# A change to a kernel

A Trainium2 kernel in raw Bass. Each change is traced through the code before it is run; then its result is given, and at the end why.

## The inputs

From the reference program:

~~~python
D_MODEL = 1024
BATCH = 1
SEQ = 256
DEPTH = 2
GRID_W = 64
CTX_LEN = 256
N_MIXERS = 3
N_LAYERS_A = (DEPTH + 2) // N_MIXERS
N_LAYERS_B = (DEPTH + 1) // N_MIXERS
N_LAYERS_C = DEPTH // N_MIXERS
N_MOD = 6
HEAD_DIM = 64
N_HEADS = D_MODEL // (2 * HEAD_DIM)
V_HEAD_DIM = 2 * HEAD_DIM
Q_BLOCK = 128
ROPE_THETA = 10000.0
D_FF = 4 * D_MODEL
HYENA_EMB_DIM = 33
HYENA_FILTER_ORDER = 64
HYENA_SHORT_WIDTH = 3
HYENA_DECAY_TARGET = 1e-2
HYENA_FAST_DECAY_PCT = 0.3
HYENA_SLOW_DECAY_PCT = 1.5
CONV_WIDTH = 31
NORM_EPS = 1e-6
LN_EPS = 1e-5
DEPTH_2 = 1
MIX = D_MODEL // 2
GM_CHUNK = 128
GM_GROUPS = 4
GM_GW = MIX // GM_GROUPS
CONV_WIDTH_2 = 4
LRU_BLOCKS = 8
LRU_BW = MIX // LRU_BLOCKS
LRU_C = 8.0
N_HEADS_2 = 8
HEAD_DIM_2 = MIX // N_HEADS_2
N_KV = 2
HPG = N_HEADS_2 // N_KV
CMP_LEN = 32
CMP_STRIDE = 16
SLC_LEN = 64
SLC_TOPN = 8
WIN = 512
NSA_Q = N_HEADS_2 * HEAD_DIM_2
NSA_KV = N_KV * HEAD_DIM_2
POOL_WINDOWS = (2, 4, 8, 16)
POOL_GROUPS = len(POOL_WINDOWS)
EPS = 1e-6
def setup_inputs(seed=0):
    out = dict(first_inputs(seed))
    for name, value in second_inputs(seed + 1).items():
        if name != "x":
            out[name + "_2"] = value
    return out
def setup_inputs(seed=0):
    import zlib
    import numpy as np
    out = dict(_drawn_inputs(seed))
    spreads = {}
    factors = {'hy_b_short': 2.827,
     'hy_b_out': 29.431,
     'gm_norm_g_2': 32.541,
     'gm_b_2': 27.744,
     'lru_ba_2': 64.0,
     'lru_bx_2': 51.35,
     'cmp_pe_2': 59.614,
     'pool_scale_2': 22.033,
     'router_b_group_2': 56.104,
     'router_b_expert_2': 42.949,
     'final_norm_g_2': 8.366,
     'attn_subln': 3.244,
     'hy_b_in': 4.776,
     'conv_b_2': 6.045,
     'lru_wa_2': 3.603,
     'norm2_g_2': 8.0}
    for name, (base, spread) in spreads.items():
        noise = np.random.default_rng([zlib.crc32(name.encode()), seed]).standard_normal(out[name].shape)
        drawn = base * np.exp(spread * noise) if base else spread * noise
        out[name] = jnp.asarray(drawn.astype(out[name].dtype))
    for name, factor in factors.items():
        out[name] = (out[name] * factor).astype(out[name].dtype)
    return out
~~~

## The kernel

This version passes the check below. Parts that the changes do not touch are left out, as marked.

~~~python
from contextlib import ExitStack
import math
import numpy as np
import concourse.bass as bass
from concourse import mybir
F32 = mybir.dt.float32
F32R = mybir.dt.float32r
ACT = mybir.ActivationFunctionType
ALU = mybir.AluOpType
AX = mybir.AxisListType.X
P = 128
D = 1024
KT = D // P
T = 256
TT = T // P
DFF = 4096
HEADS = 8
RING = 3
CW = 2048
EXPERTS = 16
DE = 512
MIX = 512
MT = MIX // P
NCMP = 15
CMP_STRIDE, CMP_LEN = 16, 32
HD = 64
LAM_INIT = 0.8 - 0.6 * math.exp(0.0)
SCALE = HD ** -0.5
# ... lines 29 to 31 left out
POOL_WINDOWS = (2, 4, 8, 16)
# ... lines 33 to 61 left out
    gate = lambda e: [mat("moe_w_gate_2", (0, e), 256 * j) for j in range(2)]
# ... lines 63 to 68 left out
    after = {w: 1 for w in range(12)}
# ... lines 70 to 77 left out
        for _ in range(after.get(w, 0)):
# ... lines 79 to 83 left out
STREAM, AT, MODS = weight_stream()
N_CHUNKS = len(STREAM)
I_QKV, I_AO, I_MLP0, I_HY, I_HO, I_MLP1, I_PROJ, I_BR, I_WO, I_MOE = (AT[w] for w in (0, 12, 16, 48, 60, 64, 96, 112, 136, 140))
# ... lines 87 to 120 left out
NCONST_B = _at
# ... lines 122 to 132 left out
    first = (p % 32) < 16
# ... lines 134 to 136 left out
    inv = (f(10000.0) ** (-(np.arange(16, dtype=f)) / f(16))).astype(f)
# ... lines 138 to 147 left out
    for qt in range(2):
# ... lines 149 to 151 left out
    rec = np.stack([1.0 / np.minimum(t + 1, w) for w in POOL_WINDOWS]).astype(f)
# ... lines 153 to 169 left out
def program(nc, A, out, upto="all"):
# ... lines 171 to 177 left out
    def s(name):
        if name not in sems:
            sems[name] = stack.enter_context(nc.semaphore(name))
        return sems[name]
    def up(value, n=None, step=0):
        return value if n is None else n * step + value
# ... lines 184 to 196 left out
        before = 0
# ... lines 198 to 213 left out
    class Chain:
# ... lines 215 to 222 left out
        def enter(self, n, step):
            self.start, self.n, self.step = self.count, n, step
        def leave(self, turns):
            assert self.count == self.start + self.step, (self.count - self.start, self.step)
            self.count, self.n, self.step = self.start + self.step * turns, None, 0
    with stack:
        def alloc(where, name, shape, dt=F32):
            return where.enter_context(nc.sbuf_tensor(name, [P, *shape], dt))
        raw = alloc(stack, "raw", [RING, CW])
        macc = alloc(stack, "macc", [RING, 256])
        whi = alloc(stack, "whi", [RING, CW], F32R)
        wlo = alloc(stack, "wlo", [RING, CW], F32R)
# ... lines 235 to 238 left out
        sq = alloc(stack, "sq", [KT, T])
# ... lines 240 to 248 left out
        hdn = alloc(stack, "hdn", [T])
        ps = stack.enter_context(nc.psum_tensor("ps", [P, 8, 512], F32))
# ... lines 251 to 282 left out
        with ExitStack() as st:
            gm = alloc(st, "gm", [2, MT, T])
            gate = alloc(st, "gate", [MT, T])
            rec = alloc(st, "rec", [MT, T + 3])
            qn = alloc(st, "qn", [MT, T])
            ksw = alloc(st, "ksw", [2, T])
            vsw = alloc(st, "vsw", [TT, 256])
            xd = alloc(st, "xd", [MT, T + 16])
            yhi = alloc(st, "yhi", [4 * MT, T], F32R)
            with ExitStack() as st2:
                ylo = alloc(st2, "ylo", [4 * MT, T], F32R)
            w1c = alloc(st, "w1c", [2, CMP_LEN * HD])
            w2c = alloc(st, "w2c", [2, HD])
            conb = alloc(st, "conb", [NCONST_B])
            gmw = alloc(st, "gmw", [MT, P])
            gmb = alloc(st, "gmb", [MT, P])
            lruw = alloc(st, "lruw", [2, MT, P])
            poolw = alloc(st, "poolw", [MT, P])
            cpe = alloc(st, "cpe", [2, CMP_LEN])
            hidc = alloc(st, "hidc", [2, 16])
            kc = alloc(st, "kc", [16])
            vc = alloc(st, "vc", [P])
            gates = alloc(st, "gates", [TT, 24])
            lru = alloc(st, "lru", [12, MT])
            sm = alloc(st, "sm", [64])
        with ExitStack() as st:
            comb = alloc(st, "comb", [EXPERTS, T])
            sg = alloc(st, "sg", [DE // P, T])
            hmid = alloc(st, "hmid", [DE // P, T])
            ehi = alloc(st, "ehi", [DE // P, T], F32R)
            elo = alloc(st, "elo", [DE // P, T], F32R)
            wr = alloc(st, "wr", [KT, 20])
# ... lines 315 to 322 left out
        def pcol(name, a=0, k=None):
            c0, n = PCOL[name]
            return par[:, c0 + a:c0 + (a + k if k else n)]
# ... lines 326 to 328 left out
        ones, ident, rot = ccol("ones"), ccol("ident"), ccol("rot")
        def over_tiles(x, n):
            return x.unsqueeze(1).to_broadcast([P, n, x.shape[1]])
        def over_cols(x, w):
            return x.unsqueeze(2).to_broadcast([P, x.shape[1], w])
        def f32(x):
            return x.bitcast(F32)
        def mod_scale(layer, part, who):
            return modv[:, layer * 48 + part * 8:layer * 48 + part * 8 + 8, who]
        lamv = std[:]
        zfeat, fw1, fw2 = y[:, 0, :], y[:, 1, 0:HD], y[:, 1, HD:3 * HD].rearrange("p (a d) -> p a d", a=2)
        farg, frnd, fpar = y[:, 2, :], y[:, 3, :], y[:, 5, 0:4]
        decay = y[:].rearrange("p (t a) c -> p t (a c)", t=TT)
        tapf, tapb = sq[:, 0:4, :].rearrange("p (t a) c -> p t (a c)", t=TT), sq[:, 4:8, :].rearrange("p (t a) c -> p t (a c)", t=TT)
# ... lines 343 to 359 stand in the diff
            W = A["weights"]
            for dst, src in [(cvec[:], A["cvec"]), (con[:], A["const"]), (par[:], A["params"]),
                             (lamv, A["attn_lambda"].partition_broadcast(P))]:
                sp.dma_start(dst, src).then_inc(s("small_loaded"), 16)
            sp.dma_start(h[:], A["x"]).then_inc(s("x_loaded"), 16)
            for j in range(4):
                if j == 2:
                    sp.dma_start(ctx[:], A["ctx"]).then_inc(s("ctx_loaded"), 16)
                sp.dma_start(mstart[:, 2 * j:2 * j + 2, :], A["mod_start"][:, 2 * j:2 * j + 2, :]).then_inc(s(f"start_loaded{j}"), 16)
# ... lines 369 to 383 left out
        @block.gpsimd
        def _(pool):
            if on("hyena"):
                pool.wait_ge(s("chunk_used"), I_HY)
                for dst, src in [(fwo[0:HD, :], A["hy_filt_w_out"]), (dft[:], A["dft"]), (idft[:], A["idft"])]:
                    pool.dma_start(dst, src).then_inc(s("hyena_loaded"), 16)
            if on("mixer"):
                pool.wait_ge(s("chunk_used"), I_PROJ)
                for dst, src in [(cpe[:], A["cmp_pe"]), (conb[:], A["const_b"]), (gmw[:], A["gm_ws"]),
                                 (gmb[:].rearrange("p a b -> p (a b)"), A["gm_b"].partition_broadcast(P)), (poolw[:], A["pool_w"])]:
                    pool.dma_start(dst, src).then_inc(s("mixer_loaded"), 16)
                for dst, src in [(w1c[:], A["cmp_w1"]), (w2c[:], A["cmp_w2"])]:
                    pool.dma_start(dst, src).then_inc(s("cmp_loaded"), 16)
                for b in (lruw[:], rec[:, :, 0:3], xd[:, :, 0:16]):
                    ins = nc.gpsimd.memset(b, 0.0)
                ins.then_inc(s("lru_clear"), 1)
                pool.wait_ge(s("lru_clear"), 1)
                for w, name in enumerate(("lru_wa", "lru_wx")):
                    for o in range(2):
                        pool.dma_start(lruw[o * HD:(o + 1) * HD, w, :, o * HD:(o + 1) * HD], A[name][o]).then_inc(s("lru_loaded"), 16)
            if on("all"):
                pool.wait_ge(s("chunk_used"), I_MOE)
                for dst, src in [(wr[:], A["router_w"]), (rb[:], A["router_b"].partition_broadcast(P)), (order4[:], A["order4"])]:
                    pool.dma_start(dst, src).then_inc(s("router_loaded"), 16)
        @block.tensor
        def _(pe):
            mm = nc.tensor.matmul
            def three(o, w0, w1, x0, x1, first, last, **kw):
                mm(o, w0, x0, start=first, stop=False, **kw)
                mm(o, w1, x0, start=False, stop=False, **kw)
                return mm(o, w0, x1, start=False, stop=last, **kw)
            def three_rows(mm, o, a0, a1, w0, w1, first, last):
                mm(o, a0, w0, start=first, stop=False)
                mm(o, a0, w1, start=False, stop=False)
                return mm(o, a1, w0, start=False, stop=last)
            def weights_ready(i, n=None, step=0):
# ... lines 420 to 426 stand in the diff
                    for x_i, (x0, x1) in enumerate(xs):
                        o = bank_of(m, x_i)
                        for k in range(kts):
                            if x_wait and m == 0 and x_i == len(xs) - 1:
                                for c, part in cuts(x_wait, "lo"):
                                    if part.start == k:
                                        pe.wait_ge(*nth(x_wait, "lo", c + 1))
# ... lines 434 to 439 stand in the diff
                tt = 0
                for x0, x1 in xs:
                    for t0 in range(TT):
                        o = out_of(tt)
                        tt += 1
                        for k in range(KT):
# ... lines 446 to 451 left out
            def modulation(i, q, n=None, step=0, turn=0):
                pe.wait_ge(s("mod_drained"), up(q + 1, n, turn))
# ... lines 454 to 516 left out
            for i, g, q in items(I_QKV, I_ATT):
# ... lines 518 to 524 left out
                if g < 4:
                    ins = tiles(i, lambda m, x_i: ps[:, b + m, x_i * T:(x_i + 1) * T], [con_x, lat],
                                x_wait="x" if g == 0 else None)
# ... lines 528 to 536 left out
            def scores(u):
                hd, qt = divmod(u, 2)
# ... lines 539 to 581 left out
            def mlp(layer, tag, i0):
# ... lines 583 to 597 left out
                for i, g, q in items(*out_span(layer)):
# ... lines 599 to 607 left out
                    used(tiles(i, lambda m, _: ps[:, 2 * (m0 % 2) + m, 0:T], [(hid_hi, hid_lo)], k0=8 * kg,
                               first=kg == 0, last=kg == 3))
# ... lines 610 to 662 left out
            u_parts = (uhi, ulo)
# ... lines 664 to 682 left out
            def nsa_scores(u):
                j, g, qt = head(u)
# ... lines 685 to 691 left out
            def nsa_turn(u):
                j, g, qt = head(u)
# ... lines 694 to 701 left out
            def nsa_values(u):
                j, g, qt = head(u)
# ... lines 704 to 712 left out
                mm(o, vc[0:NCMP, g * HD:(g + 1) * HD], cmp_t[:, qt * 8 + g * 4 + j, :], start=False, stop=True).then_inc(s("nsa_out"), 1)
            if on("mixer"):
                sum_squares("mix_in", 5)
                for g in range(16):
                    i = I_PROJ + g
                    if g >= 4:
                        pe.wait_ge(s("proj_drained"), g - 3)
# ... lines 720 to 722 left out
                    elif g == 5:
                        ins = by_token(i, lambda tt: ps[:, g % 4, tt * 256:tt * 256 + 24], [u_parts], 24)
                    else:
                        ins = tiles(i, lambda m, _: ps[:, g % 4, m * T:(m + 1) * T], [u_parts], x_wait="mix_in" if g == 0 else None)
                    used(ins)
                    if g == 2:
# ... lines 729 to 795 stand in the diff
            if on("all"):
                sum_squares("moe_in", 5)
                pe.wait_ge(*nth("moe_in", "lo", 4))
                pe.wait_ge(s("router_lo"), 1)
                for t0 in range(TT):
                    for k in range(KT):
# ... lines 802 to 845 left out
        def _(act):
            fn = nc.scalar.activation
            def split(i, n=None, step=0):
                if i >= n_chunks and n is None or i in MODS:
                    return
                sl = i % RING
                act.wait_ge(s(f"raw_loaded{sl}"), up(16 * (i // RING + 1), n, 16 * step // RING))
                if i >= RING:
                    act.wait_ge(s("chunk_used"), up(i - RING + 1, n, step))
                fn(whi[:, sl, :], raw[:, sl, :], ACT.Copy).then_inc(s("hi_ready"), 1)
            def product(i, n=None, step=0):
                act.wait_ge(s("chunk_used"), up(i + 1, n, step))
# ... lines 858 to 917 left out
            def exps(u):
# ... lines 919 to 921 left out
                for p in range(2):
                    ins = fn(ebuf[:, u % 2, p, :], ps[:, 2 * (u % 2) + p, :], ACT.Exp, scale=SCALE,
                             bias=small[:, 4 * (u % 2) + p:4 * (u % 2) + p + 1],
# ... lines 925 to 967 left out
            def relu_squared(tag, g, c, n=None, step=0):
# ... lines 969 to 972 left out
                dst = hid_hi[:, 2 * c:2 * c + 2, :] if n is None else hid_hi[:, bass.ds(n * (2 * step) + 2 * c, 2), :]
                fn(dst, r, ACT.Square).then_inc(s("mlp_hid_hi"), 1)
            def mlp(layer, tag, i0, prev):
# ... lines 976 to 978 left out
                slots, turns, rest, body, _ = mlp_plan(layer)
# ... lines 980 to 1018 left out
            if on("hyena"):
# ... lines 1020 to 1024 left out
                for g in range(12):
# ... lines 1026 to 1030 left out
                    first = (16, 8, 0)[g // 4] + 2 * (g % 4)
# ... lines 1032 to 1050 left out
            def halves(m):
                return m.rearrange("p (m t) -> p m t", m=2)
            def head(u):
                return u // 4, (u // 2) % 2, u % 2
            def part(name, b, src):
                act.wait_ge(s(name + "_ready"), 1)
                fn(yhi[:, b:b + MT, :], src, ACT.Copy).then_inc(s(name + "_hi"), 1)
            if on("mixer"):
# ... lines 1059 to 1063 left out
                for g in range(16):
# ... lines 1065 to 1070 left out
                        act.sem_inc(s("proj_drained"), 1)
# ... lines 1072 to 1083 left out
                    elif g in (10, 11):
                        fn(xd[:, a, 16:16 + T], halves(src), ACT.Copy).then_inc(s("proj_drained"), 1)
                    elif g in (12, 13):
                        fn(vg[:, :, (g - 12) * 256:(g - 12) * 256 + 256], halves(src), ACT.Gelu_apprx_tanh).then_inc(s("proj_drained"), 1)
                    else:
                        fn(ug[:, a, :], halves(src), ACT.Gelu_apprx_tanh).then_inc(s("proj_drained"), 1)
                    split(I_PROJ + g + RING)
                    if g == 3:
                        act.wait_ge(s("cmp_hidden"), 1)
                        fn(hidc[:, :, 0:NCMP], ps[:, 4, 0:32].rearrange("p (c n) -> p c n", c=2)[:, :, 0:NCMP], ACT.Gelu_apprx_tanh)\
                            .then_inc(s("cmp_gelu"), 1)
                    if g == 5:
                        act.wait_ge(s("cmp_out"), 1)
                        fn(kc[:, 0:NCMP], ps[:, 5, 0:NCMP], ACT.Copy)
                        fn(vc[0:NCMP, :].rearrange("p (g d) -> p g d", g=2), ps[0:NCMP, 6:8, 0:HD], ACT.Copy).then_inc(s("cmp_stored"), 1)
                act.wait_ge(s("proj_drained"), 16)
                for n in range(TT):
# ... lines 1101 to 1130 stand in the diff
                        if u >= 2:
                            act.wait_ge(s("nsa_turned"), u - 1)
                        for b in range(2):
                            w = 4 * (u % 2) + b
                            ins = fn(nsa_e[:, u % 2, b, 0:(qt + 1) * P], ps[:, u % 2, b * T:b * T + (qt + 1) * P], ACT.Exp, scale=SCALE,
                                     bias=sm[:, 8 + w:9 + w], accum_out=sm[:, 16 + w:17 + w])
                        ins.then_inc(s("nsa_exps"), 1)
                    if 2 <= u <= 17:
# ... lines 1139 to 1141 left out
                        if v >= 2:
                            act.wait_ge(s("nsa_out"), v - 1)
                        fn(nsa_t[:, 2 * (v % 2):2 * (v % 2) + n // 2, :].rearrange("p a c -> p (a c)"), ps[:, 2 + v % 2, 0:n * P], ACT.Copy)\
                            .then_inc(s("nsa_copied"), 1)
                    if u >= 7 and (u - 3) % 4 == 0 or u == 19:
# ... lines 1147 to 1162 stand in the diff
                    split(I_WO + g + RING)
            if on("all"):
                next_squares("moe_in", "mixed")
                root("moe_in", 5)
                act.wait_ge(s("router_loaded"), 48)
                fn(wrhi[:], wr[:], ACT.Copy).then_inc(s("router_hi"), 1)
                high("moe_in", y, uhi)
                act.wait_ge(s("group_shifted"), 1)
                fn(ro[:, 2], ro[:, 1], ACT.Exp).then_inc(s("group_exp"), 1)
                act.wait_ge(s("top_gap"), 1)
                fn(ro[:, 12, :, 0:1], ro[:, 11, :, 0:1], ACT.Exp).then_inc(s("top_exp"), 1)
                def silu(i, j, n=None):
# ... lines 1175 to 1177 left out
                    fn(sg[:, 2 * j:2 * j + 2, :], halves(ps[:, j, :]), ACT.Silu).then_inc(s("moe_silu"), 1)
# ... lines 1179 to 1210 left out
        def _(dve):
            tt, ts, stt = nc.vector.tensor_tensor, nc.vector.tensor_scalar, nc.vector.scalar_tensor_tensor
            chain = Chain(dve, "dve_chain")
            def split(i, n=None, step=0):
                if i >= n_chunks and n is None:
                    return
                sl = i % RING
                if i in MODS:
                    weigh(i, n, step)
                    return
                dve.wait_ge(s("hi_ready"), up(weights_up_to(i), n, weights_up_to(i + step) - weights_up_to(i)))
                tt(wlo[:, sl, :], raw[:, sl, :], f32(whi[:, sl, :]), ALU.subtract).then_inc(s("lo_ready"), 1)
# ... lines 1223 to 1234 left out
            def modulation(i, q, n=None, step=0, turn=0):
                dve.wait_ge(s("chunk_used"), up(i + 1, n, step))
                t0 = START_TILES + 2 * q
                dst = slice(t0, t0 + 2) if n is None else bass.ds(n * (2 * turn) + t0, 2)
                b0 = PCOL["b_mod"][0]
                bias = par[:, b0 + t0:b0 + t0 + 2] if n is None else par[:, bass.ds(n * (2 * turn) + (b0 + t0), 2)]
# ... lines 1241 to 1456 left out
            if on("hyena"):
# ... lines 1458 to 1471 left out
                for half in range(2):
# ... lines 1473 to 1475 left out
                    vc, vs, hc, hs = ps[:, c:c + 2, :], ps[:, d:d + 2, :], spec[:, 0:2, a], spec[:, 2:4, a]
# ... lines 1477 to 1498 left out
            def halves(m):
                return m.rearrange("p (m t) -> p m t", m=2)
            def head(u):
                return u // 4, (u // 2) % 2, u % 2
            def low_part(name, b, src):
                dve.wait_ge(s(name + "_hi"), 1)
                tt(ylo[:, b:b + MT, :], src, f32(yhi[:, b:b + MT, :]), ALU.subtract).then_inc(s(name + "_lo"), 1)
# ... lines 1506 to 1545 left out
            if on("mixer"):
# ... lines 1547 to 1554 left out
                for g in range(16):
# ... lines 1556 to 1559 left out
                    if g == 8:
                        dve.wait_ge(s("proj_drained"), 8)
                        dve.wait_ge(s("lru_clear"), 1)
                        dve.wait_ge(s("cmp_hidden"), 1)
# ... lines 1564 to 1566 left out
                    if 9 <= g <= 11:
# ... lines 1568 to 1571 left out
                        else:
                            ins.then_inc(s("rec_conved"), 1)
                    if g == 12:
                        dve.wait_ge(s("proj_drained"), 12)
                        trailing_sums()
                dve.wait_ge(s("v_std"), 1)
                chain(nc.vector.reciprocal(sm[:, 4:6], sm[:, 2:4]))
# ... lines 1579 to 1635 stand in the diff
                    w = 8 + 4 * (u % 2)
                    sc = ps[:, u % 2, :].rearrange("p (b k) -> p b k", b=2)
                    diag = sc[:, :, qt * P:(qt + 1) * P]
                    chain(tt(diag, diag, over_tiles(causal, 2), ALU.add))
                    chain(nc.vector.tensor_reduce(sm[:, w + 2:w + 4], sc[:, :, 0:(qt + 1) * P], AX, ALU.max))
                    ts(sm[:, w:w + 2], sm[:, w + 2:w + 4], -SCALE, None, ALU.mult).then_inc(s("nsa_max"), 1)
                def nsa_weights(u):
                    j, g, qt = head(u)
                    dve.wait_ge(s("nsa_exps"), u + 1)
                    w = 16 + 4 * (u % 2)
                    r = sm[:, w + 2:w + 4]
                    hh = g * 4 + j
                    chain(nc.vector.reciprocal(r, sm[:, w:w + 2]))
                    chain(tt(r, r, gates[:, qt, 3 * hh + 1:3 * hh + 3], ALU.mult))
                    for b in range(2):
# ... lines 1651 to 1658 stand in the diff
                        nsa_weights(u - 1)
                    if u >= 7 and (u - 3) % 4 == 0 or u == 19:
                        j = (u - 3) // 4 - 1
# ... lines 1662 to 1686 stand in the diff
                low("merged", y, uhi, ulo)
                for g in range(4):
                    dve.wait_ge(s("chunk_used"), I_WO + g + 1)
                    a = slice(2 * g, 2 * g + 2)
                    ins = tt(h[:, a, :], h[:, a, :], halves(ps[:, g, :]), ALU.add)
                    ins.then_inc(s("h"), 1)
                    split(I_WO + g + RING)
            if on("all"):
                prenorm("moe_in", h, y, pcol("norm2"))
                dve.wait_ge(s("router_hi"), 1)
                tt(wrlo[:], wr[:], f32(wrhi[:]), ALU.subtract).then_inc(s("router_lo"), 1)
# ... lines 1698 to 1787 left out
def laid_out(x):
# ... lines 1789 to 1791 left out
    for i, (name, lead, r0, rows, cols) in enumerate(STREAM):
# ... lines 1793 to 1799 left out
        width = CW // k
# ... lines 1801 to 1841 left out
~~~

## The check

Each version is built for the chip and then run in the instruction-level simulator with its race detector on. The run must end, and the outputs must be finite and agree with the reference within bounds. A version can fail by a data race, a semaphore race, a deadlock, NaN or inf, wrong values, a read of memory that it has not written, or a refusal by the build. The simulator fills memory that was never written with NaN and refuses most reads of bytes that still belong to an earlier tile.

## Change 1, to the kernel above

~~~diff
--- before.py
+++ after.py
@@ -343,17 +343,21 @@
         def bcol(name):
             c0, n = CONST_B[name]
             return conb[:, c0:c0 + n]
-        ug, vg, gated = gm[:, 0], gm[:, 1].rearrange("p (t a) c -> p t (a c)", t=TT), gm[:].rearrange("p a m t -> p (a m) t")
+        ug, vg = gm[:, 0], gm[:, 1].rearrange("p (t a) c -> p t (a c)", t=TT)
+        over_w1c = w1c[:].rearrange("p c (a t) -> p (c a) t", t=T)
+        gated, mixb = over_w1c[:, 0:KT], over_w1c[:, KT:2 * KT]
         causal, tril = bcol("causal"), bcol("tril")
         blocks = sq[:, 0:4, :].rearrange("p a c -> p (a c)")[:, 0:2 * CMP_LEN * NCMP].rearrange("p (c l n) -> p c l n", c=2, l=CMP_LEN)
         cmp_t = sq[0:NCMP].rearrange("p a c -> p (a c)").rearrange("p (u q) -> p u q", u=16)
         cmp_p = sq[:, 0, 0:2 * HEADS * NCMP].rearrange("p (t h n) -> p t h n", t=TT, h=HEADS)
-        nsa_e = y[:, 0:4, :].rearrange("p (a b) k -> p a b k", a=2)
-        nsa_t = y[:, 4:8, :]
+        nsa_e = mixb[:, 0:4, :].rearrange("p (a b) k -> p a b k", a=2)
+        nsa_t = mixb[:, 4:8, :]
         slot_of = {n: MT * b for b, n in enumerate(BRANCH_ORDER)}
         TAPS_BANK = {(0, 0): 2, (0, 1): 4, (1, 0): 4, (1, 1): 6}
         SPEC_BANK = {(0, 0): 6, (0, 1): 2, (1, 0): 6, (1, 1): 4}
         CONV_BANKS = ((2, 3, 4, 5), (6, 7, 0, 1))
+        MID = {t: (2 * (t - 9) if t < 15 else t - 3) for t in range(9, 22)}
+        END = {**{t: 2 * (t - 9) + 1 for t in range(9, 15)}, 21: 19}
         block = stack.enter_context(nc.Block())
         @block.sync
         def _(sp):
@@ -420,7 +424,7 @@
                 pe.wait_ge(s("lo_ready"), up(i + 1, n, step))
             def used(ins):
                 ins.then_inc(s("chunk_used"), 1)
-            def tiles(i, bank_of, xs, kts=8, width=2, cols=T, k0=0, first=True, last=True, x_wait=None):
+            def tiles(i, bank_of, xs, kts=8, width=2, cols=T, k0=0, first=True, last=True, x_wait=None, between=None):
                 sl = i % RING
                 span = P * width
                 for m in range(width):
@@ -434,6 +438,8 @@
                             w = k * span + m * P
                             ins = three(o, whi[:, sl, w:w + P], wlo[:, sl, w:w + P], x0[:, k0 + k, :], x1[:, k0 + k, :],
                                         first and k == 0, last and k == kts - 1)
+                    if between and m == width // 2 - 1:
+                        between()
                 return ins
             def by_token(i, out_of, xs, ncols=256):
                 sl = i % RING
@@ -729,67 +735,77 @@
                         compress()
                     if g == 4:
                         compress_out()
-                pe.wait_ge(s("v_normed"), 1)
-                pe.wait_ge(s("cmp_stored"), 1)
-                for n in range(TT):
-                    for g in range(MT):
-                        ins = mm(ps[:, 4 + g // 2, (g % 2) * T + n * P:(g % 2) * T + (n + 1) * P], vg[:, n, g * P:(g + 1) * P], gmw[:, g, :],
-                                 start=True, stop=True)
-                ins.then_inc(s("gm_mixed"), 1)
-                pe.wait_ge(s("pooled"), 1)
-                for g in range(MT):
-                    ins = mm(ps[:, 6 + g // 2, (g % 2) * T:(g % 2 + 1) * T], poolw[:, g, :], xd[:, g, 16:16 + T], start=True, stop=True)
-                ins.then_inc(s("pool_mapped"), 1)
-                pe.wait_ge(s("rec_conved"), 1)
-                pe.wait_ge(s("lru_loaded"), 16 * 4)
-                pe.wait_ge(s("proj_drained"), 16)
-                for w in range(2):
-                    for m in range(MT):
-                        ins = mm(ps[:, 2 * w + m // 2, (m % 2) * T:(m % 2 + 1) * T], lruw[:, w, m, :], sq[:, m, :], start=True, stop=True)
-                ins.then_inc(s("rec_gates"), 1)
-                pe.wait_ge(s("lru_done"), 1)
-                pe.wait_ge(s("pool_lo"), 1)
-                pe.wait_ge(s("gm_lo"), 1)
-                for qt in range(2):
-                    for g in range(2):
-                        a = slice(g * HD, (g + 1) * HD)
-                        for j in range(4):
-                            ins = mm(ps[:, 4 + 2 * qt + g, 16 * j:16 * j + NCMP], qn[a, j, qt * P:(qt + 1) * P], kc[a, 0:NCMP], start=True, stop=True)
-                ins.then_inc(s("cmp_scores"), 1)
-                pe.wait_ge(s("cmp_weights"), 1)
-                for u in range(16):
-                    ins = nc.tensor.transpose(ps[0:NCMP, u // 4, (u % 4) * P:(u % 4 + 1) * P], cmp_p[:, u // 8, u % 8, :], ident)
-                ins.then_inc(s("cmp_turned"), 1)
-                pe.wait_ge(s("cmp_t_ready"), 1)
-                for u in range(19):
+                def beside(t):
+                    if t == 0:
+                        pe.wait_ge(s("pooled"), 1)
+                        pe.wait_ge(s("cmp_stored"), 1)
+                        for g in range(MT):
+                            ins = mm(ps[:, 4 + g // 2, (g % 2) * T:(g % 2 + 1) * T], poolw[:, g, :], xd[:, g, 16:16 + T], start=True, stop=True)
+                        ins.then_inc(s("pool_mapped"), 1)
+                    if t == 1:
+                        pe.wait_ge(s("v_normed"), 1)
+                        pe.wait_ge(s("proj_drained"), 16)
+                        for n in range(TT):
+                            for g in range(MT):
+                                ins = mm(ps[:, g // 2, (g % 2) * T + n * P:(g % 2) * T + (n + 1) * P], vg[:, n, g * P:(g + 1) * P], gmw[:, g, :],
+                                         start=True, stop=True)
+                        ins.then_inc(s("gm_mixed"), 1)
+                    if t == 2:
+                        pe.wait_ge(s("rec_conved"), 1)
+                        pe.wait_ge(s("lru_loaded"), 16 * 4)
+                        pe.wait_ge(s("pool_lo"), 1)
+                        for w in range(2):
+                            for m in range(MT):
+                                ins = mm(ps[:, 2 + 2 * w + m // 2, (m % 2) * T:(m % 2 + 1) * T], lruw[:, w, m, :], sq[:, m, :], start=True, stop=True)
+                        ins.then_inc(s("rec_gates"), 1)
+                    if t == 6:
+                        pe.wait_ge(s("gm_ready"), 1)
+                        pe.wait_ge(s("rec_tanh"), 2)
+                        for qt in range(2):
+                            for g in range(2):
+                                a = slice(g * HD, (g + 1) * HD)
+                                for j in range(4):
+                                    ins = mm(ps[:, 2 * qt + g, 16 * j:16 * j + NCMP], qn[a, j, qt * P:(qt + 1) * P], kc[a, 0:NCMP], start=True, stop=True)
+                        ins.then_inc(s("cmp_scores"), 1)
+                    if t == 8:
+                        pe.wait_ge(s("cmp_weights"), 1)
+                        for u in range(16):
+                            ins = nc.tensor.transpose(ps[0:NCMP, u // 4, (u % 4) * P:(u % 4 + 1) * P], cmp_p[:, u // 8, u % 8, :], ident)
+                        ins.then_inc(s("cmp_turned"), 1)
+                def attend(u):
+                    if u == 0:
+                        pe.wait_ge(s("cmp_t_ready"), 1)
                     if u < 16:
                         nsa_scores(u)
                     if 2 <= u <= 17:
                         nsa_turn(u - 2)
-                    if 3 <= u:
+                    if 3 <= u <= 18:
                         nsa_values(u - 3)
-                pe.wait_ge(s("nsa_out_lo"), 4)
+                for t in range(24):
+                    n, g = divmod(t, 6)
+                    i = I_BR + t
+                    if g < 2:
+                        if n:
+                            pe.wait_ge(s("br_free"), 2 * n)
+                    elif g < 4:
+                        pe.wait_ge(s("mg_free"), 4 * n + g - 1)
+                    elif g == 4:
+                        pe.wait_ge(s("mg_free"), 4 * n + 4)
+                        for name, count in (("gm_lo", 1), ("pool_lo", 1), ("lru_lo", 1), ("nsa_out_lo", 4))[n:n + 1]:
+                            pe.wait_ge(s(name), count)
+                    else:
+                        pe.wait_ge(s("br_free"), 2 * n + 1)
+                    weights_ready(i)
+                    mid = (lambda: attend(MID[t])) if t in MID else None
+                    if g < 4:
+                        used(tiles(i, lambda m, _: ps[:, 6 + g % 2, m * T:(m + 1) * T], [u_parts], between=mid))
+                    else:
+                        used(tiles(i, lambda m, _: ps[:, 6 + m // 2, (m % 2) * T:(m % 2 + 1) * T], [(yhi, ylo)], kts=MT, width=4, k0=MT * n,
+                                   between=mid))
+                    beside(t)
+                    if t in END:
+                        attend(END[t])
                 pe.wait_ge(s("nsa_out_hi"), 4)
-                with pe.Fori(0, 4) as n:
-                    for g in range(6):
-                        i = I_BR + g
-                        if g < 4:
-                            pe.wait_ge(s("mg_free"), up(g + 1, n, 4))
-                        else:
-                            pe.wait_ge(s("br_free"), up(g - 3, n, 2))
-                        weights_ready(i, n, 6)
-                        if g < 4:
-                            used(tiles(i, lambda m, _: ps[:, g, m * T:(m + 1) * T], [u_parts]))
-                        else:
-                            w = i % RING
-                            for m in range(4):
-                                o = ps[:, 2 * g - 4 + m // 2, (m % 2) * T:(m % 2 + 1) * T]
-                                for k in range(MT):
-                                    x0, x1 = (v[:, bass.ds(n * MT + k, 1), :].rearrange("p a t -> p (a t)") for v in (yhi, ylo))
-                                    c = k * 512 + m * P
-                                    ins = three(o, whi[:, w, c:c + P], wlo[:, w, c:c + P], x0, x1, k == 0, k == MT - 1)
-                            used(ins)
-                pe.wait_ge(s("mg_free"), 20)
                 for g in range(4):
                     weights_ready(I_WO + g)
                     used(tiles(I_WO + g, lambda m, _: ps[:, g, m * T:(m + 1) * T], [u_parts], x_wait="merged" if g == 0 else None))
@@ -1101,30 +1117,37 @@
                     ins = fn(sq[:, 4 + 2 * n:6 + 2 * n, :].rearrange("p a c -> p (a c)"), vg[:, n, :], ACT.Square, accum_out=sm[:, n:n + 1])
                 chain(ins)
                 fn(sm[:, 2:4], sm[:, 0:2], ACT.Sqrt, bias=eps, scale=1.0 / MIX).then_inc(s("v_std"), 1)
-                part("gm", slot_of[0], y[:, 0:MT, :])
-                act.wait_ge(s("pool_mapped"), 1)
-                for g in range(MT):
-                    ins = fn(yhi[:, slot_of[3] + g, :], ps[:, 6 + g // 2, (g % 2) * T:(g % 2 + 1) * T], ACT.Copy, scale=pcol("pool_scale", g, 1))
-                ins.then_inc(s("pool_hi"), 1)
-                act.wait_ge(s("rec_gates"), 1)
-                act.wait_ge(s("gm_lo"), 1)
-                for w in range(2):
-                    for m in range(MT):
-                        ins = fn(y[:, 4 * w + m, :], ps[:, 2 * w + m // 2, (m % 2) * T:(m % 2 + 1) * T], ACT.Tanh, scale=0.5,
-                                 bias=lru[:, 8 + w, m:m + 1])
-                    ins.then_inc(s("rec_tanh"), 1)
-                act.wait_ge(s("rec_rate"), 1)
-                fn(rec[:, :, 0:T], y[:, 0:4, :], ACT.Tanh).then_inc(s("rate_tanh"), 1)
-                act.wait_ge(s("rate_tanh"), 1)
-                fn(y[:, 0:4, :], y[:, 0:4, :], ACT.Exp, scale=-1.0).then_inc(s("decay_ready"), 1)
-                act.wait_ge(s("rec_power"), 1)
-                fn(rec[:, :, 0:T], rec[:, :, 0:T], ACT.Sqrt).then_inc(s("rec_root"), 1)
-                part("lru", slot_of[1], rec[:, :, 0:T])
-                act.wait_ge(s("cmp_shifted"), 1)
-                fn(cmp_p, cmp_p, ACT.Exp, scale=SCALE).then_inc(s("cmp_exp"), 1)
-                act.wait_ge(s("cmp_turned"), 1)
-                fn(cmp_t, ps[0:NCMP, 0:4, :].rearrange("p b (u q) -> p (b u) q", u=4), ACT.Copy).then_inc(s("cmp_t_ready"), 1)
-                for u in range(20):
+                def beside(t):
+                    if t == 0:
+                        act.wait_ge(s("pool_mapped"), 1)
+                        for g in range(MT):
+                            ins = fn(yhi[:, slot_of[3] + g, :], ps[:, 4 + g // 2, (g % 2) * T:(g % 2 + 1) * T], ACT.Copy, scale=pcol("pool_scale", g, 1))
+                        ins.then_inc(s("pool_hi"), 1)
+                    if t == 2:
+                        part("gm", slot_of[0], y[:, 0:MT, :])
+                        act.wait_ge(s("rec_gates"), 1)
+                        for w in range(2):
+                            for m in range(MT):
+                                ins = fn(mixb[:, 4 * w + m, :], ps[:, 2 + 2 * w + m // 2, (m % 2) * T:(m % 2 + 1) * T], ACT.Tanh, scale=0.5,
+                                         bias=lru[:, 8 + w, m:m + 1])
+                            ins.then_inc(s("rec_tanh"), 1)
+                    if t == 3:
+                        act.wait_ge(s("rec_rate"), 1)
+                        fn(rec[:, :, 0:T], mixb[:, 0:4, :], ACT.Tanh).then_inc(s("rate_tanh"), 1)
+                        act.wait_ge(s("rate_tanh"), 1)
+                        fn(mixb[:, 0:4, :], mixb[:, 0:4, :], ACT.Exp, scale=-1.0).then_inc(s("decay_ready"), 1)
+                    if t == 4:
+                        act.wait_ge(s("rec_power"), 1)
+                        fn(rec[:, :, 0:T], rec[:, :, 0:T], ACT.Sqrt).then_inc(s("rec_root"), 1)
+                    if t == 5:
+                        part("lru", slot_of[1], rec[:, :, 0:T])
+                    if t == 6:
+                        act.wait_ge(s("cmp_shifted"), 1)
+                        fn(cmp_p, cmp_p, ACT.Exp, scale=SCALE).then_inc(s("cmp_exp"), 1)
+                    if t == 8:
+                        act.wait_ge(s("cmp_turned"), 1)
+                        fn(cmp_t, ps[0:NCMP, 0:4, :].rearrange("p b (u q) -> p (b u) q", u=4), ACT.Copy).then_inc(s("cmp_t_ready"), 1)
+                def attend(u):
                     if u < 16:
                         j, g, qt = head(u)
                         act.wait_ge(s("nsa_max"), u + 1)
@@ -1147,16 +1170,22 @@
                         j = (u - 3) // 4 - 1
                         act.wait_ge(s("nsa_out"), 4 * j + 4)
                         fn(yhi[:, slot_of[2] + j, :], ps[:, 4 + j % 2, 0:T], ACT.Copy).then_inc(s("nsa_out_hi"), 1)
-                act.drain().then_inc(s("mg_free"), 4)
-                with act.Fori(0, 4) as n:
-                    for g in range(6):
-                        i = I_BR + g
-                        product(i, n, 6)
-                        if g < 4:
-                            act.wait_ge(s("gated_free"), up(1 + g // 2, n, 2))
-                            fn(gated[:, 2 * g:2 * g + 2, :], halves(ps[:, g, :]), ACT.Tanh, scale=0.5).then_inc(s("mg_tanh"), 1)
-                            act.drain().then_inc(s("mg_free"), 1)
-                        split(i + RING, n, 6)
+                for t in range(24):
+                    n, g = divmod(t, 6)
+                    i = I_BR + t
+                    if t in MID:
+                        attend(MID[t])
+                    product(i)
+                    if g < 4:
+                        if n:
+                            act.wait_ge(s("gated_free"), 2 * n - 1 + g // 2)
+                        fn(gated[:, 2 * g:2 * g + 2, :], halves(ps[:, 6 + g % 2, :]), ACT.Tanh, scale=0.5).then_inc(s("mg_tanh"), 1)
+                        act.wait_ge(s("mg_tanh"), 4 * n + g + 1)
+                        act.sem_inc(s("mg_free"), 1)
+                    split(i + RING)
+                    beside(t)
+                    if t in END:
+                        attend(END[t])
                 high("merged", y, uhi)
                 for g in range(4):
                     product(I_WO + g)
@@ -1579,57 +1608,65 @@
                 for n in range(TT):
                     ins = ts(vg[:, n, :], vg[:, n, :], sm[:, 4 + n:5 + n], None, ALU.mult)
                 ins.then_inc(s("v_normed"), 1)
-                dve.wait_ge(s("gm_mixed"), 1)
-                for g in range(MT):
-                    ins = stt(y[:, g, :].rearrange("p (n t) -> p n t", n=TT), halves(ps[:, 4 + g // 2, (g % 2) * T:(g % 2 + 1) * T]),
-                              pcol("gm_norm", g, 1), over_tiles(gmb[:, g, :], TT), ALU.mult, ALU.add)
-                chain(ins)
-                tt(y[:, 0:MT, :], y[:, 0:MT, :], ug, ALU.mult).then_inc(s("gm_ready"), 1)
-                dve.wait_ge(s("cmp_hidden"), 1)
-                low_part("gm", slot_of[0], y[:, 0:MT, :])
-                dve.wait_ge(s("pool_hi"), 1)
-                for g in range(MT):
-                    b = slot_of[3] + g
-                    ins = stt(ylo[:, b, :], ps[:, 6 + g // 2, (g % 2) * T:(g % 2 + 1) * T], pcol("pool_scale", g, 1), f32(yhi[:, b, :]),
-                              ALU.mult, ALU.subtract)
-                ins.then_inc(s("pool_lo"), 1)
-                rate, inp, pw = y[:, 0:4, :], y[:, 4:8, :], rec[:, :, 0:T]
-                dve.wait_ge(s("rec_tanh"), 1)
-                for m in range(MT):
-                    ins = ts(rate[:, m, :], rate[:, m, :], 1.0, lru[:, 3, m:m + 1], ALU.add, ALU.mult)
-                ins.then_inc(s("rec_rate"), 1)
-                dve.wait_ge(s("rec_tanh"), 2)
-                chain(stt(inp, inp, 1.0, sq[:, 0:4, :], ALU.add, ALU.mult))
-                dve.wait_ge(s("decay_ready"), 1)
-                chain(tt(sq[:, 4:8, :], rate, rate, ALU.mult))
-                stt(pw, sq[:, 4:8, :], 1.0, pw, ALU.add, ALU.mult).then_inc(s("rec_power"), 1)
-                dve.wait_ge(s("rec_root"), 1)
-                chain(stt(inp, inp, 0.5, pw, ALU.mult, ALU.mult))
-                for m in range(MT):
-                    ins = nc.vector.tensor_tensor_scan(sq[:, m, :], rate[:, m, :], inp[:, m, :], 0.0, ALU.mult, ALU.add)
-                chain(ins)
-                tt(pw, sq[:, 0:4, :], gate[:], ALU.mult).then_inc(s("lru_ready"), 1)
-                low_part("lru", slot_of[1], pw)
-                dve.wait_ge(s("lru_lo"), 1)
-                dve.sem_inc(s("lru_done"), 1)
-                dve.wait_ge(s("cmp_scores"), 1)
-                for qt in range(2):
-                    for g in range(2):
-                        ins = tt(cmp_p[:, qt, 4 * g:4 * g + 4], ps[:, 4 + 2 * qt + g, 0:64].rearrange("p (h n) -> p h n", n=16)[:, :, 0:NCMP],
-                                 over_tiles(bcol("cmask")[:, qt * NCMP:(qt + 1) * NCMP], 4), ALU.add)
-                chain(ins)
                 flat = cmp_p.rearrange("p t h n -> p (t h) n")
                 top, inv = sm[:, 24:40], sm[:, 40:56]
-                chain(nc.vector.tensor_reduce(top, flat, AX, ALU.max))
-                tt(flat, flat, over_cols(top, NCMP), ALU.subtract).then_inc(s("cmp_shifted"), 1)
-                dve.wait_ge(s("cmp_exp"), 1)
-                chain(nc.vector.tensor_reduce(top, flat, AX, ALU.add))
-                chain(nc.vector.reciprocal(inv, top))
-                for qt in range(2):
-                    ins = stt(inv[:, 8 * qt:8 * qt + 8], inv[:, 8 * qt:8 * qt + 8], bcol("cvalid")[:, qt:qt + 1],
-                              gates[:, qt, :].rearrange("p (h b) -> p b h", b=3)[:, 0, :], ALU.mult, ALU.mult)
-                chain(ins)
-                tt(flat, flat, over_cols(inv, NCMP), ALU.mult).then_inc(s("cmp_weights"), 1)
+                rate, inp, pw = mixb[:, 0:4, :], mixb[:, 4:8, :], rec[:, :, 0:T]
+                def beside(t):
+                    if t == 0:
+                        dve.wait_ge(s("pool_hi"), 1)
+                        for g in range(MT):
+                            b = slot_of[3] + g
+                            ins = stt(ylo[:, b, :], ps[:, 4 + g // 2, (g % 2) * T:(g % 2 + 1) * T], pcol("pool_scale", g, 1), f32(yhi[:, b, :]),
+                                      ALU.mult, ALU.subtract)
+                        ins.then_inc(s("pool_lo"), 1)
+                    if t == 1:
+                        dve.wait_ge(s("gm_mixed"), 1)
+                        for g in range(MT):
+                            ins = stt(y[:, g, :].rearrange("p (n t) -> p n t", n=TT), halves(ps[:, g // 2, (g % 2) * T:(g % 2 + 1) * T]),
+                                      pcol("gm_norm", g, 1), over_tiles(gmb[:, g, :], TT), ALU.mult, ALU.add)
+                        chain(ins)
+                        tt(y[:, 0:MT, :], y[:, 0:MT, :], ug, ALU.mult).then_inc(s("gm_ready"), 1)
+                        dve.wait_ge(s("cmp_hidden"), 1)
+                    if t == 2:
+                        low_part("gm", slot_of[0], y[:, 0:MT, :])
+                    if t == 3:
+                        dve.wait_ge(s("rec_tanh"), 1)
+                        for m in range(MT):
+                            ins = ts(rate[:, m, :], rate[:, m, :], 1.0, lru[:, 3, m:m + 1], ALU.add, ALU.mult)
+                        ins.then_inc(s("rec_rate"), 1)
+                        dve.wait_ge(s("rec_tanh"), 2)
+                        chain(stt(inp, inp, 1.0, sq[:, 0:4, :], ALU.add, ALU.mult))
+                    if t == 4:
+                        dve.wait_ge(s("decay_ready"), 1)
+                        chain(tt(sq[:, 4:8, :], rate, rate, ALU.mult))
+                        stt(pw, sq[:, 4:8, :], 1.0, pw, ALU.add, ALU.mult).then_inc(s("rec_power"), 1)
+                    if t == 5:
+                        dve.wait_ge(s("rec_root"), 1)
+                        chain(stt(inp, inp, 0.5, pw, ALU.mult, ALU.mult))
+                        for m in range(MT):
+                            ins = nc.vector.tensor_tensor_scan(sq[:, m, :], rate[:, m, :], inp[:, m, :], 0.0, ALU.mult, ALU.add)
+                        chain(ins)
+                        tt(pw, sq[:, 0:4, :], gate[:], ALU.mult).then_inc(s("lru_ready"), 1)
+                    if t == 6:
+                        low_part("lru", slot_of[1], pw)
+                        dve.wait_ge(s("lru_lo"), 1)
+                        dve.wait_ge(s("cmp_scores"), 1)
+                        for qt in range(2):
+                            for g in range(2):
+                                ins = tt(cmp_p[:, qt, 4 * g:4 * g + 4], ps[:, 2 * qt + g, 0:64].rearrange("p (h n) -> p h n", n=16)[:, :, 0:NCMP],
+                                         over_tiles(bcol("cmask")[:, qt * NCMP:(qt + 1) * NCMP], 4), ALU.add)
+                        chain(ins)
+                        chain(nc.vector.tensor_reduce(top, flat, AX, ALU.max))
+                        tt(flat, flat, over_cols(top, NCMP), ALU.subtract).then_inc(s("cmp_shifted"), 1)
+                    if t == 7:
+                        dve.wait_ge(s("cmp_exp"), 1)
+                        chain(nc.vector.tensor_reduce(top, flat, AX, ALU.add))
+                        chain(nc.vector.reciprocal(inv, top))
+                        for qt in range(2):
+                            ins = stt(inv[:, 8 * qt:8 * qt + 8], inv[:, 8 * qt:8 * qt + 8], bcol("cvalid")[:, qt:qt + 1],
+                                      gates[:, qt, :].rearrange("p (h b) -> p b h", b=3)[:, 0, :], ALU.mult, ALU.mult)
+                        chain(ins)
+                        tt(flat, flat, over_cols(inv, NCMP), ALU.mult).then_inc(s("cmp_weights"), 1)
                 def nsa_max(u):
                     j, g, qt = head(u)
                     dve.wait_ge(s("nsa_scores"), u + 1)
@@ -1651,8 +1688,9 @@
                         e = nsa_e[:, u % 2, b, 0:(qt + 1) * P]
                         ins = ts(e, e, r[:, b:b + 1], None, ALU.mult)
                     ins.then_inc(s("nsa_weights"), 1)
-                dve.wait_ge(s("cmp_turned"), 1)
-                for u in range(20):
+                def attend(u):
+                    if u == 0:
+                        dve.wait_ge(s("cmp_turned"), 1)
                     if u < 16:
                         nsa_max(u)
                     if 1 <= u <= 16:
@@ -1662,25 +1700,25 @@
                         b = slot_of[2] + j
                         dve.wait_ge(s("nsa_out_hi"), j + 1)
                         tt(ylo[:, b, :], ps[:, 4 + j % 2, 0:T], f32(yhi[:, b, :]), ALU.subtract).then_inc(s("nsa_out_lo"), 1)
-                dve.wait_ge(s("nsa_out"), 16)
-                chain(nc.vector.memset(y[:], 0.0))
-                dve.drain().then_inc(s("br_free"), 2)
-                dve.drain().then_inc(s("gated_free"), 2)
-                with dve.Fori(0, 4) as n:
-                    chain.enter(n, 4)
-                    for g in range(6):
-                        i = I_BR + g
-                        if g >= 4:
-                            a = slice(4 * (g - 4), 4 * (g - 4) + 4)
-                            dve.wait_ge(s("mg_tanh"), up(4, n, 4))
-                            dve.wait_ge(s("chunk_used"), up(i + 1, n, 6))
-                            src = ps[:, 2 * g - 4:2 * g - 2, :].rearrange("p b (m t) -> p (b m) t", m=2)
-                            chain(stt(sq[:, a, :], gated[:, a, :], 1.0, src, ALU.add, ALU.mult))
-                            dve.sem_inc(s("br_free"), 1)
-                            dve.sem_inc(s("gated_free"), 1)
-                            chain(tt(y[:, a, :], y[:, a, :], sq[:, a, :], ALU.add))
-                        split(i + RING, n, 6)
-                chain.leave(4)
+                for t in range(24):
+                    n, g = divmod(t, 6)
+                    i = I_BR + t
+                    if t in MID:
+                        attend(MID[t])
+                    if g >= 4:
+                        a = slice(4 * (g - 4), 4 * (g - 4) + 4)
+                        dve.wait_ge(s("mg_tanh"), 4 * n + 4)
+                        dve.wait_ge(s("chunk_used"), i + 1)
+                        src = ps[:, 6:8, :].rearrange("p b (m t) -> p (b m) t", m=2)
+                        chain(stt(gated[:, a, :] if n else y[:, a, :], gated[:, a, :], 1.0, src, ALU.add, ALU.mult))
+                        dve.sem_inc(s("br_free"), 1)
+                        if n:
+                            chain(tt(y[:, a, :], y[:, a, :], gated[:, a, :], ALU.add))
+                        dve.sem_inc(s("gated_free"), 1)
+                    split(i + RING)
+                    beside(t)
+                    if t in END:
+                        attend(END[t])
                 for c in range(2):
                     a = slice(4 * c, 4 * c + 4)
                     ts(y[:, a, :], y[:, a, :], 0.5, None, ALU.mult).then_inc(s("normed"), 1)
~~~

### Trace

1. Hunks in order.
 - Views: `gated` and `mixb` become two halves of `over_w1c`, a view of `w1c`. `nsa_e` and `nsa_t` move from `y` to `mixb`. `MID` and `END` are new tables.
 - PE `tiles`: gains a `between` callback, run after output block `width // 2 - 1`.
 - PE mixer: the gm, pool, lru, compressed and attention work and the `Fori(0, 4)` loop become one unrolled loop of 24 chunks with `beside(t)` and `attend(u)`. Gate and branch products use banks 6 and 7, pool 4-5, gm 0-1, lru gates 2-5, compressed scores 0-3. `lru_done` goes.
 - ACT: the same split; the loop writes `gated`, `mixb`, `yhi`, and counts `mg_tanh`, `mg_free`.
 - DVE, three hunks: the same split; it writes `ylo`, `y`, `gated`, `mixb`, and counts `br_free`, `gated_free`. The memset of `y` goes.

2. View shapes. `w1c` is `[2, CMP_LEN * HD]`, that is 2 x 2048 fp32 or 16384 bytes per partition. Split at t=256 it gives 16 rows: `gated` is rows 0-7, `mixb` rows 8-15. Merging `c` with `a` is legal because row stride 2048 equals 8 x 256.

3. Are the compression weights finished with before the first `gated` write? ACT passed `act.wait_ge(s("cmp_hidden"), 1)` at projection 3, before chunk 0 of the branch loop. The name and its use before the GELU indicate the first-layer products are finished; `compress` itself is left out.

4. Which other tensor owns these bytes? The allocation reads `with ExitStack() as st2:` / `ylo = alloc(st2, "ylo", [4 * MT, T], F32R)`, and the block closes there. The next line is `w1c = alloc(st, "w1c", ...)`. `ylo` is 16 x 256 x 4 = 16384 bytes, and its space is released when its context exits. `w1c` is the next allocation and exactly the same size, so it takes the same addresses. The DVE wait on `cmp_hidden` before the first gm `low_part` fits that overlay: compression weights first, low parts afterwards. The diff does not touch these allocations. Therefore `gated[:, r]` is `ylo[:, r]`, and `mixb[:, r]` is `ylo[:, 8 + r]`.

5. Did the old code tolerate this overlay? It put `gated` on `gm` and the attention buffers on `y`, leaving these bytes to `ylo` alone after compression. The new views break that separation.

6. First trips by hand. Slots come from `BRANCH_ORDER`, which is left out, but the PE wait list `("gm_lo", ...), ("pool_lo", ...), ("lru_lo", ...), ("nsa_out_lo", 4)` paired with `k0=MT * n` indicates slots 0, 4, 8, 12.
 - Chunk 0: ACT writes `gated[0:2]`. DVE `beside(0)` writes `ylo[4:8]`, then raises `pool_lo`.
 - Chunk 2: ACT writes `gated[4:6]`, the same bytes as `ylo[4:6]`. Its waits are `product(2)`, meaning `chunk_used`, and no `gated_free` since n=0.
 - PE raises that `chunk_used` after waiting `mg_free` 1 and `weights_ready`; it waits for `pool_lo` only later, in `beside(2)`.

7. Could the chunk-2 chain order DVE's pool write by another route? `lo_ready` for chunk 2 comes from a DVE split three chunks ahead, before `beside(0)`. PE `beside(1)` waits on `v_normed`, also from before the loop, and `proj_drained`. `mg_free` comes from ACT alone. ACT's split after chunk 0 waits on load and `chunk_used`. ACT reaches `gm_ready`, which would order it, only in `beside(2)`, after the tanh write. So nothing orders DVE's write of `ylo[4:6]` before ACT's write of `gated[4:6]`. Two engines write the same SBUF bytes unordered.

8. Values on any schedule. At chunk 2 DVE `low_part("gm", ...)` writes `ylo[0:4]` over the tanh of gate chunks 0 and 1. At chunk 4 DVE computes `(gated[0:4] + 1) * src` from those low parts, so the first branch's gate is lost. At chunk 10 PE takes `ylo[4:8]` as the low part of pool, but those rows hold tanh values near unit size. On a chip the results would be finite and wrong.

9. Attention trips. `nsa_t` is `mixb[:, 4:8]`, that is `ylo[:, 12:16]`. In `attend(7)` DVE writes `ylo[:, 12]` after `nsa_out_hi` 1. That wait proves values 0-3 done, while values(4), issued in PE's `attend(7)`, reads the copy of head-turn 4 in `nsa_t` rows from 0 upward. No printed DVE wait separates them; the body of `nsa_values` is left out. This is a further conflict on the same overlay.

10. The remaining PSUM places. Chunk 0 enters bank 6 without waiting `cmp_stored`; yet its `weights_ready` needs an ACT split issued after that copy, and ACT is strict FIFO by the Trainium skill's TensorE page. Chunk 2 waits `mg_free` 1, chunk 3 waits 2, chunk 4 waits 4, chunk 5 waits `br_free` 1, chunk 6 waits 2. Those counts match the drains. Lru gates in banks 4-5 follow `pool_lo`; compressed scores in 0-3 follow `gm_ready` and `rec_tanh` 2.

11. Does the interleaving deadlock? `MID` gives 0,2,4,6,8,10 then 12 to 18 and `END` gives 1,3,5,7,9,11 and 19, so u runs 0 to 19 in order on all three engines. PE `attend(u)` needs weights(u-2) and copies(u-3), made in earlier turns; ACT and DVE need scores(u), issued early in PE's turn. Chunk 22 needs `nsa_out_lo` 4 from END of chunk 21. No cycle shows among the printed waits.

12. `between` and the dropped memset. Block 0 closes in bank 6 before `attend` runs, and a later start clears bits, not data, per the Trainium skill's PSUM page. For n=0 DVE writes all of `y[:, 0:4]` and `y[:, 4:8]`, so no memset is needed. The in-place multiply has one PSUM input, which VectorE may read.

13. Weighing: the overlay of `gated` and `mixb` on `ylo` is the fault. On a chip wrong values are certain once it runs, but here the unordered writes of rows 4-5 occur by chunk 2, long before output comparison, and the race detector is on. The forecast is a data race between ACT's gate tanh and DVE's pool low part.

Verdict before the run: it fails with a data race (chance of passing: 4 in 100).

### Result

The version failed with a data race.

~~~text
RaceCondition: Single-core race (core 0)
WRITE(w1c) without proper synchronization with prior op WRITE(ylo) which is DVE instruction #1107, but this WRITE is only synchronized with DVE instructions through #1105.
Prior Instruction I-11663 : DVE TensorScalarPtr wait:S[pool_hi]>=1 out=[dt.float32r@ylo_set+1024:[[4096, 128], [1, 256]]] in=[dt.float32@ps_set+2048:[[4096, 128], [1, 256]], dt.float32@par_set+341:[[361, 128], [1, 1]], dt.float32@yhi_set+1024:[[4096, 128], [1, 256]]] op0=AluOpType.mult reverse0=False op1=AluOpType.subtract reverse1=False apply_transpose=False is_tensor_scalar_addr=False is_scalar_tensor_tensor=True is_tensor_tensor_scan=False negate_second_output=False 
Current Instruction I-9170 : ACT Activation wait:S[chunk_used]>=155 out=[dt.float32@w1c_set+1024:[[4096, 128], [1, 512]]] in=[dt.float32@ps_set+3072:[[4096, 128], [1, 512]], 0, 0.5, 0] func=ActivationFunctionType.Tanh  update:S[mg_tanh]++1
~~~

## Trying a fix

Steps 4, 6 and 7 found it. `w1c_set+1024` is `gated` row 4, written by ACT at chunk 2 (`chunk_used` 155); `ylo_set+1024` is pool's row 4, whose DVE write #1107 lies past #1105. A repair must keep both views off `ylo`, preferably without more SBUF.

~~~diff
--- before.py
+++ after.py
@@ -345,6 +345,9 @@
             return conb[:, c0:c0 + n]
         ug, vg = gm[:, 0], gm[:, 1].rearrange("p (t a) c -> p t (a c)", t=TT)
-        over_w1c = w1c[:].rearrange("p c (a t) -> p (c a) t", t=T)
-        gated, mixb = over_w1c[:, 0:KT], over_w1c[:, KT:2 * KT]
+        mixb = gm[:].rearrange("p a m t -> p (a m) t")
+        def gated(n, r, k):
+            if r >= MT:
+                return xd[:, r - MT:r - MT + k, 16:16 + T]
+            return gate[:, r:r + k, :] if n else y[:, MT + r:MT + r + k, :]
         causal, tril = bcol("causal"), bcol("tril")
         blocks = sq[:, 0:4, :].rearrange("p a c -> p (a c)")[:, 0:2 * CMP_LEN * NCMP].rearrange("p (c l n) -> p c l n", c=2, l=CMP_LEN)
@@ -1180,5 +1183,5 @@
                         if n:
                             act.wait_ge(s("gated_free"), 2 * n - 1 + g // 2)
-                        fn(gated[:, 2 * g:2 * g + 2, :], halves(ps[:, 6 + g % 2, :]), ACT.Tanh, scale=0.5).then_inc(s("mg_tanh"), 1)
+                        fn(gated(n, 2 * g, 2), halves(ps[:, 6 + g % 2, :]), ACT.Tanh, scale=0.5).then_inc(s("mg_tanh"), 1)
                         act.wait_ge(s("mg_tanh"), 4 * n + g + 1)
                         act.sem_inc(s("mg_free"), 1)
@@ -1711,8 +1714,9 @@
                         dve.wait_ge(s("chunk_used"), i + 1)
                         src = ps[:, 6:8, :].rearrange("p b (m t) -> p (b m) t", m=2)
-                        chain(stt(gated[:, a, :] if n else y[:, a, :], gated[:, a, :], 1.0, src, ALU.add, ALU.mult))
+                        gv = gated(n, 4 * (g - 4), 4)
+                        chain(stt(gv if n else y[:, a, :], gv, 1.0, src, ALU.add, ALU.mult))
                         dve.sem_inc(s("br_free"), 1)
                         if n:
-                            chain(tt(y[:, a, :], y[:, a, :], gated[:, a, :], ALU.add))
+                            chain(tt(y[:, a, :], y[:, a, :], gv, ALU.add))
                         dve.sem_inc(s("gated_free"), 1)
                     split(i + RING)
~~~

`mixb` on `gm` starts after `gm_ready`. Gate rows 4-7 use `xd` after `pool_mapped`; rows 0-3 use `y[:, 4:8]` in the first branch, then `gate` after `lru_ready`. ACT passes each of these waits, and chunk 5 overwrites `y[:, 4:8]` only after chunk 4's chained read. No SBUF is added and `gated_free` counts still fit. The main risk is a left-out late use of `y`, or another hidden fault in the interleaving. Chance of passing: 77 in 100.

The patched version passed the check.

The pass confirms that the race is gone and the outputs agree; the patched version was not run on a chip. The patch cures the fault: `gated` and `mixb` leave `ylo`'s bytes, with no wait added and the interleaving kept. It gives up the single `gated` view on `w1c`. That `y[:, 4:8]` is idle by chunk 0 partly rests on left-out lines. No placement was tested alone.

## Why change 1 failed

Where two tensors share bytes, an access of one must be ordered against an access of the other on the same bytes whenever at least one of the two is a write, and no value may be overwritten before its last use. The sharing here comes from the allocation: `st2` closes before `w1c` is allocated, so `w1c` takes the bytes of `ylo`. Before the change `gated` lay on `gm` and the attention buffers on `y`, so these bytes passed once, from `w1c` to `ylo`, behind `cmp_hidden`.

A chip would be harmed too: by the code, gm low parts overwrite the gate tanh before chunk 4 reads it, on any schedule (not run).

The trace in hindsight. The forecast was right. Steps 4, 6 and 7 decided it: the overlay, the chunk-2 write, and the missing `pool_lo` order.

Step 12 is false in "Block 0 closes in bank 6 before `attend` runs". At t=9, g=3, the bank is `6 + g % 2` = 7; in width-4 chunks, blocks 0 and 1 both close first.

Step 3 guessed `compress`. Step 6 inferred the slots; the message confirms 4 for pool. Step 9 leaned on unprinted `nsa_values` and an inferred slot 12. The result settles the shared address of `w1c` and `ylo`.

The further faults, lost gates and pool low parts in step 8 and `nsa_t` over `ylo` in step 9, are absent from the patched version, where both views leave `w1c`.

To carry over. When a change places new scratch on an old buffer, find every other tensor that the allocator places on those addresses. Check that each of its accesses that conflicts with the new use is ordered against it, and that neither overwrites a value that the other still needs.
